# A change to a kernel

A Trainium2 kernel in Tile. Each change is traced through the code before it is run; then its result is given, and at the end why.

## The inputs

From the reference program:

~~~python
D_MODEL = 1024
BATCH = 1
SEQ = 512
DEPTH = 2
GRID_W = 64
CTX_LEN = 256
N_MOD = 9
D_FF = 2816
ALPHA = (2 * DEPTH) ** 0.25
BETA = (8 * DEPTH) ** -0.25
EPS = 1e-6
A_HEADS = 6
A_KV_HEADS = 2
HEAD_DIM = 64
ROPE_THETA = 10000.0
Q_BLOCK = 128
HY_WIDTH = 256
HY_EMB = 33
HY_BANDS = (HY_EMB - 1) // 2
HY_ORDER = 64
HY_TARGET = 1e-2
HY_FAST = 0.3
HY_SLOW = 1.5
C_HEADS = 6
C_Q_LORA = 256
C_KV_LORA = 128
C_NOPE = 64
C_ROPE = 32
C_V = 64
A_WIDTH = A_HEADS * HEAD_DIM
C_WIDTH = C_HEADS * C_V
D_MIX = A_WIDTH + HY_WIDTH + C_WIDTH
A_COLS = (A_HEADS + 2 * A_KV_HEADS) * HEAD_DIM
B_COLS = 3 * HY_WIDTH
C_COLS = C_Q_LORA + C_KV_LORA + C_ROPE
P_IN = A_COLS + B_COLS + C_COLS
kernel_name = "hybrid_parallel_gqa_hyena_mla_block"
~~~

The reference program's inputs, by name, type and shape:

~~~text
x: float32 [1, 512, 1024]
c: float32 [1, 1024]
ctx: float32 [1, 256, 1024]
c_ctx: float32 [1024]
ada_w: float32 [2, 1024, 9216]
ada_b: float32 [2, 9216]
ffn1_w_gu: float32 [2, 1024, 5632]
ffn1_w_down: float32 [2, 2816, 1024]
ffn2_w_gu: float32 [2, 1024, 5632]
ffn2_w_down: float32 [2, 2816, 1024]
ln_g: float32 [2, 3, 1024]
ln_b: float32 [2, 3, 1024]
w_in: float32 [2, 1024, 1824]
w_out: float32 [2, 1024, 1024]
a_q_norm: float32 [2, 64]
a_k_norm: float32 [2, 64]
hy_conv_w: float32 [2, 3, 768]
hy_conv_b: float32 [2, 768]
hy_f_w1: float32 [2, 33, 64]
hy_f_b1: float32 [2, 64]
hy_f_w2: float32 [2, 64, 64]
hy_f_b2: float32 [2, 64]
hy_f_w3: float32 [2, 64, 64]
hy_f_b3: float32 [2, 64]
hy_f_w4: float32 [2, 64, 512]
hy_f_freq: float32 [2, 64]
hy_bias: float32 [2, 256]
mla_q_norm: float32 [2, 256]
mla_kv_norm: float32 [2, 128]
mla_w_uq: float32 [2, 256, 576]
mla_w_ukv: float32 [2, 128, 768]
~~~

## The kernel

This version passes the check below. Parts that the changes do not touch are left out, as marked.

~~~python
import math
from contextlib import ExitStack
import numpy as np
import concourse.bass as bass
import concourse.tile as tile
from concourse import mybir
from concourse._compat import with_exitstack
from concourse.masks import make_identity
F32 = mybir.dt.float32
F32R = mybir.dt.float32r
I32 = mybir.dt.int32
AF = mybir.ActivationFunctionType
ALU = mybir.AluOpType
AX = mybir.AxisListType
PSUM = bass.MemoryType.PSUM
DRAM = bass.MemoryType.DRAM
L = 2
D = 1024
SEQ = 512
CTX = 256
NTOK = SEQ + CTX
NT = NTOK // 128
NLT = SEQ // 128
KT = D // 128
DFF = 2816
NF = DFF // 128
ALPHA = (2 * L) ** 0.25
EPS = 1e-6
PARTS = (6, 6, 4, 6)
MAGIC = 12582912.0
TWO_PI_1 = 6.28125
TWO_PI_2 = 0.0019350051879882812
TWO_PI_3 = 2.0 * math.pi - TWO_PI_1 - TWO_PI_2
U_BUFS = 18
W_BUFS = 12
RAW_BUFS = 3
TMP_BUFS = 4
class Core:
    def __init__(self, ctx, tc, a, out):
        self.tc, self.nc, self.a, self.out = tc, tc.nc, a, out
        pool = lambda name, bufs, **k: ctx.enter_context(tc.tile_pool(name=name, bufs=bufs, **k))
        self.cpool = pool("consts", 1)
        self.lpool = pool("layer", 1)
        self.hpool = pool("hid", 1)
        self.upool = pool("units", U_BUFS)
        self.wpool = pool("weights", W_BUFS)
        self.rpool = pool("raw", RAW_BUFS)
        self.tpool = pool("temps", TMP_BUFS)
        self.spool = pool("small", 8)
        self.dpool = pool("scratch", 1, space=DRAM)
        self.ppool = pool("psum", 4, space=PSUM)
        self.n = 0
        self.flip = 0
        nc = self.nc
        self.H = self.hpool.tile([128, KT, NTOK], F32R, tag="Hhi", name="Hhi")
        self.Hl = self.hpool.tile([128, KT, NTOK], F32R, tag="Hlo", name="Hlo")
        self.ident = self.const([128, 128], "ident")
        make_identity(nc, self.ident)
        self.ones = self.const([128, 128], "ones")
        nc.gpsimd.memset(self.ones, 1.0)
    def nm(self, s):
        self.n += 1
        return f"{s}_{self.n}"
    def const(self, shape, tag, dt=F32, pool=None):
        return (pool or self.cpool).tile(shape, dt, tag=tag, name=self.nm(tag))
    def unit(self, dt=F32):
        return self.upool.tile([128, 1024], dt, tag="u", name=self.nm("u"))
    def tmp(self):
        return self.tpool.tile([128, 1024], F32, tag="t", name=self.nm("t"))
    def small(self, n=32):
        return self.spool.tile([128, 32], F32, tag="s", name=self.nm("s"))[:, :n]
    def ps(self):
        return self.ppool.tile([128, 1024], F32, tag="p", name=self.nm("p"))
    def load(self, dst, src):
        self.nc.sync.dma_start(dst, src)
    def copy(self, out, in_):
        self.flip ^= 1
        if self.flip:
            self.nc.scalar.copy(out, in_)
        else:
            self.nc.vector.tensor_copy(out, in_)
    def weights(self, src, n, after=None):
        nc = self.nc
        raw = self.rpool.tile([128, 1024], F32, tag="r", name=self.nm("raw"))
        self.load(raw[:, :n], src)
        hi = self.wpool.tile([128, 1024], F32R, tag="w", name=self.nm("whi"))
        lo = self.wpool.tile([128, 1024], F32R, tag="w", name=self.nm("wlo"))
        if after is None:
            nc.scalar.copy(hi[:, :n], raw[:, :n])
        else:
            with self.tc.issue_after(after):
                nc.scalar.copy(hi[:, :n], raw[:, :n])
        nc.vector.tensor_tensor(lo[:, :n], raw[:, :n], hi[:, :n].bitcast(F32), ALU.subtract)
        return hi, lo
    def mm3(self, out, sh, sl, mh, ml, first, last):
        mm = self.nc.tensor.matmul
        mm(out, sh, mh, start=first, stop=False)
        mm(out, sh, ml, start=False, stop=False)
        return mm(out, sl, mh, start=False, stop=last)
    def split(self, hi, lo, src, scale=None):
        nc = self.nc
        if scale is None:
            nc.scalar.copy(hi, src)
            nc.vector.tensor_tensor(lo, src, hi.bitcast(F32), ALU.subtract)
        else:
            nc.scalar.activation(hi, src, AF.Copy, scale=scale)
            nc.vector.scalar_tensor_tensor(lo, src, scale, hi.bitcast(F32), ALU.mult, ALU.subtract)
    def rsqrt(self, y, v, t):
        ts, tt = self.nc.vector.tensor_scalar, self.nc.vector.tensor_tensor
        stt = self.nc.vector.scalar_tensor_tensor
        one = v.shape[-1] == 1
        def vyy(t):
            if one:
                stt(t, v, y, y, ALU.mult, ALU.mult)
            else:
                tt(t, v, y, ALU.mult)
                tt(t, t, y, ALU.mult)
# ... lines 118 to 132 left out
    def norm_stats(self, x):
        nc = self.nc
        st = self.small(24)
# ... lines 136 to 142 left out
        return r[:, 1:2], r[:, 3:4]
    def pre(self, l, j, x, kind, rescale=True):
        nc = self.nc
        rstd, nmr = self.norm_stats(x)
        hn = self.tmp()
        nc.scalar.activation(hn, x, AF.Identity, bias=nmr, scale=rstd)
        if rescale:
            nc.gpsimd.tensor_scalar(x, x, ALPHA, None, ALU.mult)
        p = self.ps()
        for k in range(KT):
            nc.tensor.transpose(p[:, 128 * k:128 * k + 128], hn[:, 128 * k:128 * k + 128], self.ident)
        h = self.tmp()
        i = 0 if j < NLT else 1
        sh, sc = self.mcol[l][kind], self.mcol[l][kind + 1]
        for k in range(KT):
            nc.scalar.activation(h[:, 128 * k:128 * k + 128], p[:, 128 * k:128 * k + 128], AF.Identity,
                                 bias=sh[:, k, i:i + 1], scale=sc[:, k, i:i + 1])
        h = h.rearrange("p (k t) -> p k t", k=KT)
        hi, lo = self.H[:, :, 128 * j:128 * j + 128], self.Hl[:, :, 128 * j:128 * j + 128]
        nc.scalar.copy(hi, h)
        nc.vector.tensor_tensor(lo, h, hi.bitcast(F32), ALU.subtract)
    def post(self, j, P, acc, c0, gate, gb):
        nc = self.nc
        t = self.tmp()
        n = D - c0
        nc.vector.tensor_tensor(t[:, :n], acc, gate[:, c0:], ALU.mult)
        nc.gpsimd.tensor_tensor(P[:, c0:], P[:, c0:], t[:, :n], ALU.add)
        rstd, nmr = self.norm_stats(P)
        nc.scalar.activation(P, P, AF.Identity, bias=nmr, scale=rstd)
        nc.gpsimd.tensor_tensor(P, P, gb[0], ALU.mult)
        nc.vector.tensor_tensor(P, P, gb[1], ALU.add)
    def gates(self, l, kind):
        g = []
        for i in range(2 if (l == 0 or kind == 2) else 1):
            t = self.unit()
            self.load(t, self.grow[l][kind][i].partition_broadcast(128))
            g.append(t)
        return g
    def gain(self, l, i):
        g, b = self.unit(), self.unit()
        self.load(g, self.a["ln_g"][l, i].partition_broadcast(128))
        self.load(b, self.a["ln_b"][l, i].partition_broadcast(128))
        return g, b
    def ada_setup(self):
        nc = self.nc
# ... lines 188 to 193 left out
        self.grow = [{k: self.dpool.tile([2, D], F32, tag=f"grow{l}{k}", name=f"grow{l}{k}") for k in (2, 5, 8)}
                     for l in range(L)]
    def ada(self, l, kind, big=False):
        nc = self.nc
        p = self.ps()
        for k in range(KT):
            w = self.unit() if big else self.rpool.tile([128, 1024], F32, tag="r", name=self.nm("adaw"))
            self.load(w, self.a["ada_w"][l, k, :, kind * D:(kind + 1) * D])
            for j in range(4):
                nc.tensor.matmul(p[32 * j:32 * j + 32, 0:256], self.cpad[:, k, :], w[:, 256 * j:256 * j + 256],
                                 start=k == 0, stop=k == KT - 1, tile_position=(0, 32 * j))
        m = self.tmp()
        self.load(m[:, 256:512], self.a["ada_b"][l, kind].unsqueeze(1).broadcast_to([4, 32, 256]))
        nc.vector.tensor_tensor(m[:, 0:256], p[:, 0:256], m[:, 256:512], ALU.add)
        if kind % 3 == 2:
            if kind != 5:
                nc.vector.tensor_scalar(m[:, 0:256], m[:, 0:256], 0.5, None, ALU.mult)
            for j in range(4):
                self.load(self.grow[l][kind][:, 256 * j:256 * j + 256], m[32 * j:32 * j + 2, 0:256])
            return
        q = self.ps()
        for h in range(2):
            nc.tensor.transpose(q[:, 128 * h:128 * h + 128], m[:, 128 * h:128 * h + 128], self.ident)
        src = q[:, 0:256].rearrange("p (h j r) -> p h j r", h=2, j=4)[:, :, :, 0:2]
        dst = self.mcol[l][kind].rearrange("p (j h) i -> p h j i", h=2)
        for h in range(2):
            nc.vector.tensor_scalar(dst[:, h], src[:, h], 1.0 if kind % 3 == 1 else 0.0, None, ALU.add)
    def ffn(self, l, s, ntok, P, fillers=()):
# ... lines 222 to 227 left out
        F = 0
        fillers = list(fillers)
        for pi, n in enumerate(PARTS):
            acts = []
            for f2 in range(0, n, 2):
                aLh, aLl = self.unit(F32R), self.unit(F32R)
                aC = None if lat_only else self.unit(F32R).rearrange("p (f s t) -> p f s t", f=2, s=2)
                wts, pc = [], None
                def lat(f):
                    gu = [self.weights(wgu[l, F + f2 + f, i], 1024) for i in range(2)]
                    wts.append(gu)
# ... lines 239 to 264 left out
            def stat(f, j):
                aLh, aLl, aC = acts[f // 2]
                if j < NLT:
                    c = 512 * (f % 2) + 128 * j
                    return aLh[:, c:c + 128], aLl[:, c:c + 128]
                c = 128 * (j - NLT)
                return aC[:, f % 2, 0, c:c + 128], aC[:, f % 2, 1, c:c + 128]
# ... lines 272 to 310 left out
            F += n
    def act(self, g, u, hi, lo, n):
        nc = self.nc
        t = self.tmp()[:, :n]
        nc.scalar.activation(t, g, AF.Silu)
        nc.vector.tensor_tensor(t, t, u, ALU.mult)
        nc.scalar.copy(hi, t)
        nc.gpsimd.tensor_tensor(lo, t, hi.bitcast(F32), ALU.subtract)
# ... lines 319 to 324 left out
        src, k = x[:33, :n], 33
# ... lines 326 to 384 left out
    def filter_setup(self):
# ... lines 386 to 392 left out
        for l, n in ((0, SEQ), (0, CTX), (1, SEQ)):
            self.spec[l, n] = self.dpool.tile([128, 2, 2 * n], F32, tag=f"spec{l}{n}", name=f"spec{l}{n}")
    def rms(self, ssq, n):
        w = ssq.shape[-1]
        v, y, t = self.small(w), self.small(w), self.small(w)
        self.nc.vector.tensor_scalar(v, ssq, 1.0 / n, EPS, ALU.mult, ALU.add)
        self.rsqrt(y, v, t)
        return y
    def head_norm(self, p, nh, dst):
        nc = self.nc
        sq = self.tmp()[:, :64 * nh]
        nc.scalar.activation(sq, p, AF.Square)
        ss = self.small(nh)
        nc.vector.tensor_reduce(ss, sq.rearrange("p (h d) -> p h d", h=nh), AX.X, ALU.add)
        r = self.rms(ss, 64)
        nc.vector.tensor_tensor(dst.rearrange("p (h d) -> p h d", h=nh), p.rearrange("p (h d) -> p h d", h=nh),
                                r.unsqueeze(2).broadcast_to([128, nh, 64]), ALU.mult)
    def rope(self, dst, src, nh, d, ct, st, t):
        gp = self.nc.gpsimd.tensor_tensor
        h2 = d // 2
        s = src.rearrange("p (h d) -> p h d", h=nh)
        tt = t.rearrange("p (h d) -> p h d", h=nh)
        bc = lambda x, n: x.unsqueeze(1).broadcast_to([128, nh, n])
        gp(tt[:, :, :h2], s[:, :, h2:], bc(st[:, :h2], h2), ALU.mult)
        gp(tt[:, :, h2:], s[:, :, :h2], bc(st[:, h2:], h2), ALU.mult)
        gp(s, s, bc(ct, d), ALU.mult)
        for x in dst:
            gp(x, s, tt, ALU.add)
# ... lines 421 to 432 left out
    def mix_setup(self):
        a = self.a
        self.ropeC = self.const([128, 2, NLT, 32], "ropeC")
        self.load(self.ropeC, a["ropeC"])
    def proj(self, l, name, nu, ku, n, toks, use):
        ws = [self.weights(self.a[name][l, i], ku * n) for i in range(nu)]
        for j in toks:
            p = self.ps()[:, :n]
            for k in range(KT):
                wh, wl = ws[k // ku]
                c = (k % ku) * n
                jj = slice(128 * j, 128 * j + 128)
                self.mm3(p, self.H[:, k, jj], self.Hl[:, k, jj], wh[:, c:c + n], wl[:, c:c + n], k == 0, k == KT - 1)
            use(j, p)
    def mix(self, l, need_ctx):
        nc, a, tc = self.nc, self.a, self.tc
        T = nc.tensor.transpose
        toks = range(NT)
        qtoks = range(NT if need_ctx else NLT)
        nq = len(qtoks)
        streams = ((0, NLT), (NLT, NT)) if need_ctx else ((0, NLT),)
        both = ((0, NLT), (NLT, NT))
        self.rope_tables(l)
        lc = lambda shape, tag, src: (lambda t: (self.load(t, src), t)[1])(self.const(shape, tag, pool=self.lpool))
        convw = lc([128, 6, 4], "convw", a["hy_conv"][l])
        dskip = lc([128, 2], "dskip", a["hy_bias"][l])
        mlag = lc([128, 3], "mlag", a["mla_g"][l])
        kL = [self.unit(F32R) for _ in range(2)]
        kC = self.unit(F32R)
        V = [self.unit() for _ in range(3)]
        Vj = lambda j, c0, c1: V[j // 2][:, 512 * (j % 2) + c0:512 * (j % 2) + c1]
        cT = [self.wpool.tile([128, 1024], F32R, tag="w", name=self.nm("ckv")) for _ in range(2)]
        kR = self.unit(F32R)
        kvt = {}
        def use_kv(j, p):
            t = self.unit()
            kvt[j] = t
            lat = j < NLT
            kn = self.tmp()
            self.head_norm(p[:, 0:128], 2, kn[:, 0:128])
            kd = t[:, 0:256].rearrange("p (h r d) -> p h r d", h=2, r=2)
            if lat:
                self.rope([kd[:, :, r] for r in range(2)], kn[:, 0:128], 2, 64, self.rtab[:, 2, j], self.rtab[:, 3, j],
                          kn[:, 128:256])
            else:
                for r in range(2):
                    nc.gpsimd.tensor_tensor(kd[:, :, r], kn[:, 0:128].rearrange("p (h d) -> p h d", h=2),
                                            self.qkg[:, 2].unsqueeze(1).broadcast_to([128, 2, 64]), ALU.mult)
            nc.scalar.copy(Vj(j, 0, 128), p[:, 128:256])
            ss = self.small(1)
            nc.scalar.activation(kn[:, 256:384], p[:, 256:384], AF.Square, accum_out=ss)
            r = self.rms(ss, 128)
            nc.scalar.activation(t[:, 256:384], p[:, 256:384], AF.Copy, scale=r)
            kr = t[:, 384:480].rearrange("p (r d) -> p r d", r=3)
            if lat:
                nc.scalar.copy(kn[:, 384:416], p[:, 384:416])
                self.rope([kr[:, r:r + 1] for r in range(3)], kn[:, 384:416], 1, 32, self.ropeC[:, 0, j],
                          self.ropeC[:, 1, j], kn[:, 416:448])
            else:
                nc.scalar.copy(kr, p[:, 384:416].unsqueeze(1).broadcast_to([128, 3, 32]))
# ... lines 493 to 527 left out
        QL = [self.unit(F32R) for _ in range(3)]
        QC = [self.unit(F32R) for _ in range(2)] if need_ctx else None
        qst = lambda QL, QC, h, j: (QL[h // 2][:, 512 * (h % 2) + 128 * j:512 * (h % 2) + 128 * j + 128] if j < NLT else
                                    QC[h // 4][:, 256 * (h % 4) + 128 * (j - NLT):256 * (h % 4) + 128 * (j - NLT) + 128])
        def stack(dst, p, odd):
            o = 64 * odd
            src, hi, lo = p[o:o + 64], dst[o:o + 64], dst[64 - o:128 - o]
            nc.scalar.copy(hi, src)
            nc.vector.tensor_tensor(lo, src, hi.bitcast(F32), ALU.subtract)
        for j0, j1 in streams:
            n = 128 * (j1 - j0)
            for hp in range(3):
                p = self.ps()[:, :n]
                for j in range(j0, j1):
                    T(p[:, 128 * (j - j0):128 * (j - j0) + 128], qtj(j)[:, 128 * hp:128 * hp + 128], self.ident)
                for r in range(2):
                    h = 2 * hp + r
                    dst = (QL[h // 2][:, 512 * (h % 2):512 * (h % 2) + 512] if j0 == 0 else
                           QC[h // 4][:, 256 * (h % 4):256 * (h % 4) + 256])
                    stack(dst, p, r)
        cqt = [self.unit() for _ in range((nq + 3) // 4)]
        cqj = lambda j: cqt[j // 4][:, 256 * (j % 4):256 * (j % 4) + 256]
        def use_cq(j, p):
            t, ss = self.tmp(), self.small(1)
            nc.scalar.activation(t[:, :256], p, AF.Square, accum_out=ss)
            r = self.rms(ss, 256)
            nc.scalar.activation(cqj(j), p, AF.Copy, scale=r)
        self.proj(l, "w_cq", 2, 4, 256, qtoks, use_cq)
        cqL = [self.wpool.tile([128, 1024], F32R, tag="w", name=self.nm("cqL")) for _ in range(2)]
        cqC = self.wpool.tile([128, 1024], F32R, tag="w", name=self.nm("cqC")) if need_ctx else None
        cqs = lambda k, j0, j1: ((cqL[0][:, 512 * k + 128 * j0:512 * k + 128 * j1],
                                  cqL[1][:, 512 * k + 128 * j0:512 * k + 128 * j1]) if j0 < NLT else
                                 (cqC[:, 256 * k + 128 * (j0 - NLT):256 * k + 128 * (j1 - NLT)],
                                  cqC[:, 512 + 256 * k + 128 * (j0 - NLT):512 + 256 * k + 128 * (j1 - NLT)]))
        for j0, j1 in streams:
            for k in range(2):
                p = self.ps()[:, :128 * (j1 - j0)]
                for j in range(j0, j1):
                    T(p[:, 128 * (j - j0):128 * (j - j0) + 128], cqj(j)[:, 128 * k:128 * k + 128], self.ident)
                hi, lo = cqs(k, j0, j1)
                self.split(hi, lo, p, mlag[:, k:k + 1])
        hyL = [self.unit() for _ in range(2)]
        hyC = self.unit() if need_ctx else None
        hys = lambda i, s: (hyL[i // 2][:, 512 * (i % 2):512 * (i % 2) + 512] if s == 0 else
                            hyC[:, 256 * i:256 * i + 256])
        for ch in range(2):
# ... lines 574 to 597 left out
        def score_a(S, h, j):
            q = qst(QL, QC, h, j)
            kv = h // 3
            for i in range(2):
                if j < NLT:
                    nc.tensor.matmul(S[:, 0:512], q, kL[i][:, 512 * kv:512 * kv + 512], start=i == 0, stop=i == 1)
                o = 512 if j < NLT else 0
                nc.tensor.matmul(S[:, o:o + 256], q, kC[:, 512 * i + 256 * kv:512 * i + 256 * kv + 256],
                                 start=i == 0, stop=i == 1)
        for hp in range(3):
# ... lines 608 to 613 left out
        for j in toks:
# ... lines 615 to 617 left out
            p = self.ps()[:, :384]
            self.mm3(p, st[0], st[1], uq2[0][:, 512:896], uq2[1][:, 512:896], True, True)
            nc.scalar.copy(Vj(j, 128, 512), p)
        CS = 96 ** -0.5
        qr = [self.unit() for _ in range((nq + 1) // 2)]
        qrj = lambda j: qr[j // 2][:, 512 * (j % 2):512 * (j % 2) + 192]
        for j in qtoks:
            p = self.ps()[:, :192]
            for i in range(2):
                for k in range(2):
                    hi, lo = cqs(k, j, j + 1)
                    nc.tensor.matmul(p, (hi, lo)[i].bitcast(F32), uqr[:, k], start=i + k == 0, stop=i + k == 2)
            if j < NLT:
                t = self.tmp()
                nc.scalar.mul(t[:, 0:192], p, CS)
                self.rope([qrj(j).rearrange("p (h d) -> p h d", h=6)], t[:, 0:192], 6, 32, self.ropeC[:, 0, j],
                          self.ropeC[:, 1, j], t[:, 192:384])
            else:
                nc.scalar.mul(qrj(j), p, CS)
        last = None
        for hp in range(3):
            QN, QR = self.unit(F32R), self.unit(F32R)
            QX = self.unit(F32R) if need_ctx else None
            KN = [self.unit(F32R) for _ in range(2)]
            KX = self.unit(F32R)
            for r in range(2):
                h = 2 * hp + r
                for s, (j0, j1) in enumerate(both):
                    n = 128 * (j1 - j0)
                    p = self.ps()[:, :n]
                    self.mm3(p, uk[0][:, 128 * h:128 * h + 128], uk[1][:, 128 * h:128 * h + 128],
                             cT[s][:, 0:n], cT[s][:, n:2 * n], True, True)
                    if s == 0:
                        self.split(KN[0][:, 512 * r:512 * r + 512], KN[1][:, 512 * r:512 * r + 512], p)
                    else:
                        self.split(KX[:, 256 * r:256 * r + 256], KX[:, 512 + 256 * r:768 + 256 * r], p)
                wq, o = (uq1, 256 * h) if h < 4 else (uq2, 256 * (h - 4))
                for s, (j0, j1) in enumerate(streams):
                    n = 128 * (j1 - j0)
                    p = self.ps()
                    for k in range(2):
                        c = o + 128 * k
                        hi, lo = cqs(k, j0, j1)
                        last = self.mm3(p[:, :n], wq[0][:, c:c + 128], wq[1][:, c:c + 128], hi, lo, k == 0, k == 1)
                    dst = QN[:, 512 * r:512 * r + 512] if s == 0 else QX[:, 256 * r:256 * r + 256]
                    nc.scalar.mul(dst, p[:, :n], CS)
                    nc.vector.scalar_tensor_tensor(dst[64:128], p[64:128, :n], CS, dst[64:128].bitcast(F32),
                                                   ALU.mult, ALU.subtract)
                    for j in range(j0, j1):
                        x = self.small(32)
                        c = 512 + 128 * (j - j0)
                        t3 = self.spool.tile([128, 96], F32, tag="q3", name=self.nm("q3"), bufs=4)
                        nc.gpsimd.tensor_copy(t3.rearrange("p (r d) -> p r d", r=3),
                                              qrj(j)[:, 32 * h:32 * h + 32].unsqueeze(1).broadcast_to([128, 3, 32]))
                        T(p[:96, c:c + 128], t3, self.ident)
                    dst = QR[:96, 512 * r:512 * r + 512] if s == 0 else QX[:96, 512 + 256 * r:768 + 256 * r]
                    nc.scalar.copy(dst, p[:96, 512:512 + n])
                    nc.vector.tensor_tensor(dst[32:64], p[32:64, 512:512 + n], dst[32:64].bitcast(F32), ALU.subtract)
            def score_c(S, h, j):
                r = h % 2
                if j < NLT:
# ... lines 679 to 684 left out
                for i in range(2):
                    if j < NLT:
                        nc.tensor.matmul(S[:, 0:512], qn, KN[i][:, 512 * r:512 * r + 512], start=i == 0, stop=False)
                    nc.tensor.matmul(S[:, o:o + 256], qn, KX[:, 512 * i + 256 * r:512 * i + 256 * r + 256],
                                     start=i == 0, stop=False)
                if j < NLT:
                    nc.tensor.matmul(S[:, 0:512], qr_, kR[:96, 0:512], start=False, stop=True)
                nc.tensor.matmul(S[:, o:o + 256], qr_, kR[:96, 512:768], start=False, stop=True)
            ev = self.attend(score_c, lambda h, j: Vj(j, 128 + 64 * h, 192 + 64 * h), 2 * hp, qtoks, 5 + hp)
            if hp == 1:
                self.after = ev
    def attend(self, score, vals, h0, qtoks, kt):
        nc = self.nc
        o = self.ps()
        for j in qtoks:
            keys = range(NT) if j < NLT else range(NLT, NT)
            n = 128 * len(keys)
            pts = []
            for r in range(2):
                S = self.ps()
                score(S, h0 + r, j)
                st = self.small(3)
                nc.vector.tensor_reduce(st[:, 0:1], S[:, :n], AX.X, ALU.max, negate=True)
                P = self.tmp()
                e = nc.scalar.activation(P[:, :n], S[:, :n], AF.Exp, bias=st[:, 0:1], accum_out=st[:, 1:2])
                nc.vector.reciprocal(st[:, 2:3], st[:, 1:2])
                nc.gpsimd.tensor_scalar(P[:, :n], P[:, :n], st[:, 2:3], None, ALU.mult)
                p = self.ps()
                for i in range(len(keys)):
                    nc.tensor.transpose(p[:, 128 * i:128 * i + 128], P[:, 128 * i:128 * i + 128], self.ident)
                PT = self.tmp()
                self.copy(PT[:, :n], p[:, :n])
                pts.append(PT)
            for i, k in enumerate(keys):
                for r in range(2):
                    nc.tensor.matmul(o[64 * r:64 * r + 64, 128 * j:128 * j + 128], vals(h0 + r, k),
                                     pts[r][:, 128 * i:128 * i + 128], start=i == 0, stop=i == len(keys) - 1,
                                     tile_position=(0, 64 * r))
        n = 128 * len(qtoks)
        self.split(self.H[:, kt, :n], self.Hl[:, kt, :n], o[:, :n])
        return e.ins
    def hyena(self, l, hys, dskip, streams):
        nc, a = self.nc, self.a
        for s, (j0, j1) in enumerate(streams):
            nt = j1 - j0
            n = 128 * nt
            uT = self.unit()
            p = self.ps()
            for j in range(nt):
                for c in range(2):
                    nc.tensor.transpose(p[:, 256 * j + 128 * c:256 * j + 128 * c + 128],
                                        hys(c, s)[:, 128 * j:128 * j + 128], self.ident)
            self.copy(uT[:, :256 * nt], p[:, :256 * nt])
            tb, U = [], []
            r = 1024 // n
            for i in range(2):
                us = []
                for q in range((nt * n + 1023) // 1024):
                    u = self.unit()
                    m = min(r, nt)
                    self.load(u.rearrange("p (m k) -> p m k", k=n)[:, :m],
                              a[f"hy_t{n}"][i, r * q:r * q + m].rearrange("m p k -> p m k"))
                    us.append(u)
                tb.append(us)
            at = lambda i, t, c, w: tb[i][(t * n + c) // 1024][:, (t * n + c) % 1024:(t * n + c) % 1024 + w]
            for i in range(2):
                p = self.ps()
                for k in range(nt):
                    for t in range(nt):
                        nc.tensor.matmul(p[:, 256 * k:256 * k + 256], at(i, t, 128 * k, 128),
                                         uT[:, 256 * t:256 * t + 256], start=t == 0, stop=t == nt - 1)
                U.append(p)
            w = 256 * nt
            G = self.unit(), self.unit()
            for i in range(2):
                self.load(G[i][:, :w], self.spec[l, n][:, i])
            Y = self.unit(), self.unit()
            t = self.tmp()
            tt = nc.vector.tensor_tensor
            tt(Y[0][:, :w], U[0][:, :w], G[0][:, :w], ALU.mult)
            tt(Y[1][:, :w], U[0][:, :w], G[1][:, :w], ALU.mult)
            tt(t[:, :w], U[1][:, :w], G[1][:, :w], ALU.mult)
            nc.gpsimd.tensor_tensor(Y[0][:, :w], Y[0][:, :w], t[:, :w], ALU.subtract)
            t = self.tmp()
            tt(t[:, :w], U[1][:, :w], G[0][:, :w], ALU.mult)
            nc.gpsimd.tensor_tensor(Y[1][:, :w], Y[1][:, :w], t[:, :w], ALU.add)
            for c in range(2):
                p = self.ps()[:, :n]
                for k in range(nt):
                    for i in range(2):
                        nc.tensor.matmul(p, Y[i][:, 256 * k + 128 * c:256 * k + 128 * c + 128], at(i, k, 0, n),
                                         start=k + i == 0, stop=k == nt - 1 and i == 1)
                y = self.tmp()[:, :n]
                nc.vector.scalar_tensor_tensor(y, hys(c, s), dskip[:, c:c + 1], p, ALU.mult, ALU.add)
                nc.gpsimd.tensor_tensor(y, y, hys(2 + c, s), ALU.mult)
                self.split(self.H[:, 3 + c, 128 * j0:128 * j1], self.Hl[:, 3 + c, 128 * j0:128 * j1], y)
    def mix_out(self, l, ntok):
# ... lines 782 to 785 left out
        P = [self.unit() for _ in range(ntok)]
        for j in range(ntok):
            self.load(P[j], self.xs[l][128 * j:128 * j + 128])
            nc.gpsimd.tensor_scalar(P[j], P[j], ALPHA, None, ALU.mult)
        acc = [self.ps() for _ in range(ntok // 2)]
        for kp in range(4):
            wh, wl = self.weights(w[l, kp, 0], 1024, after=self.after)
            for g in range(2):
                k = 2 * kp + g
                for j in range(ntok):
                    jj = slice(128 * j, 128 * j + 128)
                    self.mm3(acc[j // 2][:, 512 * (j % 2):512 * (j % 2) + 512], self.H[:, k, jj], self.Hl[:, k, jj],
                             wh[:, 512 * g:512 * g + 512], wl[:, 512 * g:512 * g + 512], k == 0, k == KT - 1)
        for q in range(ntok // 2):
            t = self.tmp()
            nc.vector.tensor_tensor(t.rearrange("p (j c) -> p j c", j=2), acc[q].rearrange("p (j c) -> p j c", j=2),
                                    gate[0 if 2 * q < NLT else 1][:, 0:512].unsqueeze(1).broadcast_to([128, 2, 512]),
                                    ALU.mult)
            for r in range(2):
                x = P[2 * q + r][:, 0:512]
                nc.gpsimd.tensor_tensor(x, x, t[:, 512 * r:512 * r + 512], ALU.add)
        ws = [self.weights(w[l, kp, 1], 1024, after=self.after) for kp in range(4)]
        for j in range(ntok):
            p = self.ps()[:, :512]
            jj = slice(128 * j, 128 * j + 128)
            for k in range(KT):
                wh, wl = ws[k // 2]
                c = 512 * (k % 2)
                self.mm3(p, self.H[:, k, jj], self.Hl[:, k, jj], wh[:, c:c + 512], wl[:, c:c + 512], k == 0, k == KT - 1)
            self.post(j, P[j], p, 512, gate[0 if j < NLT else 1], gb)
            yield j, P
    def run(self):
        nc = self.nc
        self.ada_setup()
        self.filter_setup()
        self.mix_setup()
        self.xs = [self.dpool.tile([NTOK, D], F32, tag=f"xs{l}", name=f"xs{l}") for l in range(L)]
        for k in (0, 1):
            self.ada(0, k, big=True)
        P = [self.unit() for _ in range(NT)]
        for j in range(NT):
            self.load(P[j], self.a["x_all"][128 * j:128 * j + 128])
            self.pre(0, j, P[j], 0)
        self.ada(0, 2)
        self.filters(0, SEQ, 0)
        self.filters(0, CTX, SEQ)
        self.filters(1, SEQ, 0)
        for l in range(L):
            last = l == L - 1
            fill = [lambda k=k: self.ada(l, k) for k in (3, 4, 5)]
            for j in self.ffn(l, 1, NT, P, fill):
                self.load(self.xs[l][128 * j:128 * j + 128], P[j])
                self.pre(l, j, P[j], 3, rescale=False)
            del P
            self.mix(l, not last)
            for k in (6, 7, 8):
                self.ada(l, k)
            n = NLT if last else NT
            for j, P in self.mix_out(l, n):
                self.pre(l, j, P[j], 6)
            fill = [lambda k=k: self.ada(l + 1, k) for k in (0, 1, 2)] if not last else []
            for j in self.ffn(l, 2, n, P, fill):
                if last:
                    self.load(self.out[128 * j:128 * j + 128], P[j])
                else:
                    self.pre(l + 1, j, P[j], 0)
@with_exitstack
def backbone_kernel(ctx: ExitStack, tc: tile.TileContext, a, out):
    Core(ctx, tc, a, out).run()
def _tables():
    f = np.float32
    def rope(rot):
        rows = SEQ // 64
        row = np.repeat(np.arange(rows, dtype=f), 64)
        col = np.tile(np.arange(64, dtype=f), rows)
        nf = rot // 4
        inv = (f(10000.0) ** (-np.arange(nf, dtype=f) / f(nf))).astype(f)
        ang = np.concatenate([row[:, None] * inv, col[:, None] * inv], -1).astype(f)
        c, s = np.cos(ang).astype(f), np.sin(ang).astype(f)
        t = np.stack([np.concatenate([c, c], -1), np.concatenate([-s, s], -1)])
        return np.ascontiguousarray(t.reshape(2, NLT, 128, rot).transpose(2, 0, 1, 3))
    out = {"ropeA": rope(64), "ropeC": rope(32)}
    z, dec = [], []
    deltas = np.abs(np.linspace(math.log(1e-2) / 1.5, math.log(1e-2) / 0.3, 256, dtype=f))
    for n in (SEQ, CTX):
        t = np.linspace(0.0, 1.0, n, dtype=f)[:, None]
        w = (f(2.0 * math.pi) * np.arange(n, dtype=f)[:, None] / f(n)).astype(f)
        fr = np.linspace(1e-4, 15, 16, dtype=f)[None, :]
        z.append(np.concatenate([t, np.cos(fr * w), -np.sin(fr * w)], -1).astype(f).T)
        dec.append(np.exp(-t * deltas).astype(f).reshape(n // 128, 128, 256))
        k = np.arange(n, dtype=np.float64)
        a1 = np.pi * np.outer(2 * k + 1, 2 * k + 1) / (4 * n)
        a2 = np.pi * np.outer(k, 2 * k + 1) / (2 * n)
        for name, ang in ((f"hy_t{n}", a1), (f"hy_ft{n}", a2)):
            out[name] = np.stack([np.cos(ang), np.sin(ang)]).astype(f).reshape(2, n // 128, 128, n)
    out["hy_z"] = np.concatenate(z, 1)
    out["hy_decay"] = np.concatenate(dec, 0)
    return out
def kernel(**inputs):
# ... lines 885 to 926 left out
    aps = {k: nc.dram_tensor(f"in_{k}", v.shape, mybir.dt.from_np(v.dtype), kind="ExternalInput").ap()
           for k, v in arr.items()}
    out = nc.dram_tensor("out_x", (SEQ, D), F32, kind="ExternalOutput").ap()
# ... lines 930 to 934 left out
~~~

## The check

Each version is built for the chip and then run in the instruction-level simulator with its race detector on. The run must end, and the outputs must be finite and agree with the reference within bounds. A version can fail by a data race, a semaphore race, a deadlock, NaN or inf, wrong values, a read of memory that it has not written, or a refusal by the build. The simulator fills memory that was never written with NaN and refuses most reads of bytes that still belong to an earlier tile. Tile gives a tile its slot at its first write; tiles of one tag take their slots in the order in which the code first writes them, while other ready work may be reordered; a deadlock over slots is found when the kernel is built.

## Change 1, to the kernel above

~~~diff
--- before.py
+++ after.py
@@ -1,3 +1,4 @@
+import heapq
 import math
 from contextlib import ExitStack
 import numpy as np
@@ -35,9 +36,226 @@
 W_BUFS = 12
 RAW_BUFS = 3
 TMP_BUFS = 4
+S_BUFS = 12
+class Recorder:
+    WRITES = ("out", "accum_out")
+    LAT = {"same": 130.0, "cross": 180.0, "dma": 2000.0}
+    def __init__(self, nc):
+        self.nc = nc
+        self.ops = []
+        self.touch, self.first = {}, {}
+        self.pools = {}
+        for e in ("tensor", "vector", "scalar", "gpsimd", "sync"):
+            setattr(self, e, _Engine(self, e))
+    def tile(self, pool, shape, dt, tag, name, bufs):
+        t = pool.tile(shape, dt, tag=tag, name=name, bufs=bufs)
+        ap = t[:]
+        self.pools[ap.tensor.name] = (pool.name if hasattr(pool, "name") else id(pool), tag, bufs)
+        return t
+    @staticmethod
+    def region(x):
+        name, pat, off = x.tensor.name, list(x.ap), x.offset
+        if x.space == DRAM:
+            g, quads, rows = 1024, 1, pat
+        else:
+            row = 1
+            for d in x.tensor.shape[1:]:
+                row *= d
+            p0, off = divmod(off, row)
+            g = 512 if x.space == PSUM else 16
+            quads, rows = 0, pat[1:]
+            for q in range(p0 // 32, (p0 + pat[0][1] - 1) // 32 + 1):
+                quads |= 1 << q
+            if x.space == PSUM:
+                quads = 15
+        runs = [off]
+        tail = 1
+        for st, n in sorted((tuple(r) for r in rows), key=lambda r: -abs(r[0])):
+            if st == tail or st <= g and n > 1:
+                tail = max(tail, st * (n - 1) + tail) if st != tail else st * n
+            else:
+                runs = [r + st * i for r in runs for i in range(n if st else 1)]
+        bits = 0
+        for r in runs:
+            a, b = r // g, (r + tail - 1) // g
+            bits |= ((1 << (b - a + 1)) - 1) << a
+        return name, bits, quads
+    def record(self, eng, method, args, kw):
+        reads, writes = [], []
+        for i, x in enumerate(args):
+            if isinstance(x, bass.AP):
+                (writes if i == 0 else reads).append(x)
+        for k, x in kw.items():
+            if isinstance(x, bass.AP):
+                (writes if k in self.WRITES else reads).append(x)
+        if method == "matmul" and not kw.get("start"):
+            reads.append(writes[0])
+        n = len(self.ops)
+        deps, tiles = set(), set()
+        for acc, wr in ((reads, False), (writes, True)):
+            for x in acc:
+                name, bits, quads = self.region(x)
+                if x.space == DRAM and str(name).startswith("in_"):
+                    continue
+                tiles.add(name)
+                f = self.first.setdefault(name, n)
+                if f != n:
+                    deps.add(f)
+                log = self.touch.setdefault(name, [])
+                keep = []
+                for e in log:
+                    m, w, b, q = e
+                    if (wr or w) and b & bits and q & quads and m != n:
+                        deps.add(m)
+                    if wr and w | True and (b & ~bits) == 0 and (q & ~quads) == 0 and m != n:
+                        continue
+                    keep.append(e)
+                keep.append((n, wr, bits, quads))
+                self.touch[name] = keep
+        self.ops.append((eng, method, args, kw, deps, tiles, self.cost(eng, method, args, kw)))
+    @staticmethod
+    def cost(eng, method, args, kw):
+        out = args[0]
+        n = 1
+        for d in out.shape[1:]:
+            n *= d
+        if eng == "sync":
+            b = 4 * n * out.shape[0]
+            return 60.0 + b / 340.0
+        if eng == "tensor":
+            if method == "transpose":
+                return 110.0
+            f = 4.0 if args[1].dtype == F32 else 1.0
+            if f == 4.0 and args[1].shape[-1] <= 64:
+                f *= args[1].shape[-1] / 128.0
+            if f == 1.0 and n < 256:
+                f = 4.0
+            return 3.0 + f * n / 2.4
+        ins = [x for x in args[1:] if isinstance(x, bass.AP)]
+        psum = any(x.space == PSUM for x in ins)
+        for x in ins:
+            m = 1
+            for d in x.shape[1:]:
+                m *= d
+            n = max(n, m)
+        if eng == "scalar":
+            small = sum(isinstance(kw.get(k), bass.AP) for k in ("bias", "scale", "accum_out"))
+            return (90.0 if not psum else 52.0) + 93.0 * small + 0.833 * n
+        if eng == "gpsimd":
+            return 150.0 + (3.5 if method == "tensor_scalar" else 1.0 if method == "tensor_copy" else 2.2) * n
+        if method == "reciprocal":
+            return 65.0 + 6.3 * n
+        fast = method in ("tensor_scalar", "tensor_copy", "memset") and not psum
+        return 68.0 + (0.52 if fast else 1.04) * n
+    def order(self):
+        ops = self.ops
+        N = len(ops)
+        succ = [[] for _ in range(N)]
+        need = [0] * N
+        for n, op in enumerate(ops):
+            need[n] = len(op[4])
+            for m in op[4]:
+                succ[m].append(n)
+        left, first = {}, {}
+        queue = {}
+        for n, op in enumerate(ops):
+            for t in op[5]:
+                left[t] = left.get(t, 0) + 1
+                if t not in first:
+                    first[t] = n
+                    if t in self.pools:
+                        queue.setdefault(self.pools[t], []).append(t)
+        opens = [[] for _ in range(N)]
+        turn, free, freed = {}, {}, {}
+        for tag, ts in queue.items():
+            if len(ts) > tag[2]:
+                turn[tag] = 0
+                free[tag] = [0.0] * tag[2]
+                for t in ts:
+                    opens[first[t]].append((tag, t))
+        rank = {t: i for ts in queue.values() for i, t in enumerate(ts)}
+        ends = {}
+        ready = [0.0] * N
+        when = {e: 0.0 for e in ("tensor", "vector", "scalar", "gpsimd", "sync")}
+        future = {e: [] for e in when}
+        avail = {e: [] for e in when}
+        parked = {}
+        res = []
+        def offer(n):
+            t0 = ready[n]
+            for tag, t in opens[n]:
+                if turn[tag] != rank[t] or not free[tag]:
+                    parked.setdefault(tag, []).append(n)
+                    return
+                t0 = max(t0, free[tag][0])
+            heapq.heappush(future[ops[n][0]], (t0, n))
+        for n in range(N):
+            if not need[n]:
+                offer(n)
+        while len(res) < N:
+            best = None
+            for e in when:
+                while future[e] and future[e][0][0] <= when[e]:
+                    heapq.heappush(avail[e], heapq.heappop(future[e])[1])
+                if avail[e]:
+                    t0 = when[e]
+                elif future[e]:
+                    t0 = future[e][0][0]
+                else:
+                    continue
+                if best is None or t0 < best[0]:
+                    best = (t0, e)
+            t0, e = best
+            when[e] = t0
+            while future[e] and future[e][0][0] <= t0:
+                heapq.heappush(avail[e], heapq.heappop(future[e])[1])
+            n = heapq.heappop(avail[e])
+            lost = [tag for tag, t in opens[n] if turn[tag] != rank[t] or not free[tag] or free[tag][0] > t0]
+            if lost:
+                offer(n)
+                if not any(n in v for v in parked.values()) and all(free[tag][0] <= t0 for tag, _ in opens[n]):
+                    raise AssertionError("slot")
+                continue
+            wake = []
+            for tag, t in opens[n]:
+                heapq.heappop(free[tag])
+                turn[tag] += 1
+                wake.append(tag)
+            res.append(n)
+            end = t0 + ops[n][6]
+            when[e] = end
+            done = end + (self.LAT["dma"] if e == "sync" else 0.0)
+            for m in succ[n]:
+                lat = 0.0 if e == "tensor" == ops[m][0] else self.LAT["same" if e == ops[m][0] else "cross"]
+                ready[m] = max(ready[m], done + lat)
+                need[m] -= 1
+                if not need[m]:
+                    offer(m)
+            for t in ops[n][5]:
+                left[t] -= 1
+                ends[t] = max(ends.get(t, 0.0), done)
+                if not left[t] and t in self.pools and self.pools[t] in free:
+                    tag = self.pools[t]
+                    heapq.heappush(free[tag], ends[t] + self.LAT["cross"])
+                    wake.append(tag)
+            for tag in wake:
+                for m in parked.pop(tag, ()):
+                    offer(m)
+        self.end = max(when.values())
+        return res
+    def issue(self):
+        for n in self.order():
+            eng, method, args, kw = self.ops[n][:4]
+            getattr(getattr(self.nc, eng), method)(*args, **kw)
+class _Engine:
+    def __init__(self, rec, eng):
+        self._rec, self._eng = rec, eng
+    def __getattr__(self, method):
+        return lambda *a, **k: self._rec.record(self._eng, method, a, k)
 class Core:
     def __init__(self, ctx, tc, a, out):
-        self.tc, self.nc, self.a, self.out = tc, tc.nc, a, out
+        self.tc, self.a, self.out = tc, a, out
+        self.nc = Recorder(tc.nc)
         pool = lambda name, bufs, **k: ctx.enter_context(tc.tile_pool(name=name, bufs=bufs, **k))
         self.cpool = pool("consts", 1)
         self.lpool = pool("layer", 1)
@@ -46,31 +264,30 @@
         self.wpool = pool("weights", W_BUFS)
         self.rpool = pool("raw", RAW_BUFS)
         self.tpool = pool("temps", TMP_BUFS)
-        self.spool = pool("small", 8)
+        self.spool = pool("small", S_BUFS)
         self.dpool = pool("scratch", 1, space=DRAM)
         self.ppool = pool("psum", 4, space=PSUM)
         self.n = 0
         self.flip = 0
-        nc = self.nc
         self.H = self.hpool.tile([128, KT, NTOK], F32R, tag="Hhi", name="Hhi")
         self.Hl = self.hpool.tile([128, KT, NTOK], F32R, tag="Hlo", name="Hlo")
         self.ident = self.const([128, 128], "ident")
-        make_identity(nc, self.ident)
+        make_identity(tc.nc, self.ident)
         self.ones = self.const([128, 128], "ones")
-        nc.gpsimd.memset(self.ones, 1.0)
+        tc.nc.gpsimd.memset(self.ones, 1.0)
     def nm(self, s):
         self.n += 1
         return f"{s}_{self.n}"
     def const(self, shape, tag, dt=F32, pool=None):
-        return (pool or self.cpool).tile(shape, dt, tag=tag, name=self.nm(tag))
+        return self.nc.tile(pool or self.cpool, shape, dt, tag, self.nm(tag), 1)
     def unit(self, dt=F32):
-        return self.upool.tile([128, 1024], dt, tag="u", name=self.nm("u"))
+        return self.nc.tile(self.upool, [128, 1024], dt, "u", self.nm("u"), U_BUFS)
     def tmp(self):
-        return self.tpool.tile([128, 1024], F32, tag="t", name=self.nm("t"))
+        return self.nc.tile(self.tpool, [128, 1024], F32, "t", self.nm("t"), TMP_BUFS)
     def small(self, n=32):
-        return self.spool.tile([128, 32], F32, tag="s", name=self.nm("s"))[:, :n]
+        return self.nc.tile(self.spool, [128, 32], F32, "s", self.nm("s"), S_BUFS)[:, :n]
     def ps(self):
-        return self.ppool.tile([128, 1024], F32, tag="p", name=self.nm("p"))
+        return self.nc.tile(self.ppool, [128, 1024], F32, "p", self.nm("p"), 4)
     def load(self, dst, src):
         self.nc.sync.dma_start(dst, src)
     def copy(self, out, in_):
@@ -79,24 +296,20 @@
             self.nc.scalar.copy(out, in_)
         else:
             self.nc.vector.tensor_copy(out, in_)
-    def weights(self, src, n, after=None):
-        nc = self.nc
-        raw = self.rpool.tile([128, 1024], F32, tag="r", name=self.nm("raw"))
+    def weights(self, src, n):
+        nc = self.nc
+        raw = self.nc.tile(self.rpool, [128, 1024], F32, "r", self.nm("raw"), RAW_BUFS)
         self.load(raw[:, :n], src)
-        hi = self.wpool.tile([128, 1024], F32R, tag="w", name=self.nm("whi"))
-        lo = self.wpool.tile([128, 1024], F32R, tag="w", name=self.nm("wlo"))
-        if after is None:
-            nc.scalar.copy(hi[:, :n], raw[:, :n])
-        else:
-            with self.tc.issue_after(after):
-                nc.scalar.copy(hi[:, :n], raw[:, :n])
+        hi = self.nc.tile(self.wpool, [128, 1024], F32R, "w", self.nm("whi"), W_BUFS)
+        lo = self.nc.tile(self.wpool, [128, 1024], F32R, "w", self.nm("wlo"), W_BUFS)
+        nc.scalar.copy(hi[:, :n], raw[:, :n])
         nc.vector.tensor_tensor(lo[:, :n], raw[:, :n], hi[:, :n].bitcast(F32), ALU.subtract)
         return hi, lo
     def mm3(self, out, sh, sl, mh, ml, first, last):
         mm = self.nc.tensor.matmul
         mm(out, sh, mh, start=first, stop=False)
         mm(out, sh, ml, start=False, stop=False)
-        return mm(out, sl, mh, start=False, stop=last)
+        mm(out, sl, mh, start=False, stop=last)
     def split(self, hi, lo, src, scale=None):
         nc = self.nc
         if scale is None:
@@ -197,7 +410,7 @@
         nc = self.nc
         p = self.ps()
         for k in range(KT):
-            w = self.unit() if big else self.rpool.tile([128, 1024], F32, tag="r", name=self.nm("adaw"))
+            w = self.unit() if big else self.nc.tile(self.rpool, [128, 1024], F32, "r", self.nm("adaw"), RAW_BUFS)
             self.load(w, self.a["ada_w"][l, k, :, kind * D:(kind + 1) * D])
             for j in range(4):
                 nc.tensor.matmul(p[32 * j:32 * j + 32, 0:256], self.cpad[:, k, :], w[:, 256 * j:256 * j + 256],
@@ -461,7 +674,7 @@
         kC = self.unit(F32R)
         V = [self.unit() for _ in range(3)]
         Vj = lambda j, c0, c1: V[j // 2][:, 512 * (j % 2) + c0:512 * (j % 2) + c1]
-        cT = [self.wpool.tile([128, 1024], F32R, tag="w", name=self.nm("ckv")) for _ in range(2)]
+        cT = [self.nc.tile(self.wpool, [128, 1024], F32R, "w", self.nm("ckv"), W_BUFS) for _ in range(2)]
         kR = self.unit(F32R)
         kvt = {}
         def use_kv(j, p):
@@ -553,8 +766,8 @@
             r = self.rms(ss, 256)
             nc.scalar.activation(cqj(j), p, AF.Copy, scale=r)
         self.proj(l, "w_cq", 2, 4, 256, qtoks, use_cq)
-        cqL = [self.wpool.tile([128, 1024], F32R, tag="w", name=self.nm("cqL")) for _ in range(2)]
-        cqC = self.wpool.tile([128, 1024], F32R, tag="w", name=self.nm("cqC")) if need_ctx else None
+        cqL = [self.nc.tile(self.wpool, [128, 1024], F32R, "w", self.nm("cqL"), W_BUFS) for _ in range(2)]
+        cqC = self.nc.tile(self.wpool, [128, 1024], F32R, "w", self.nm("cqC"), W_BUFS) if need_ctx else None
         cqs = lambda k, j0, j1: ((cqL[0][:, 512 * k + 128 * j0:512 * k + 128 * j1],
                                   cqL[1][:, 512 * k + 128 * j0:512 * k + 128 * j1]) if j0 < NLT else
                                  (cqC[:, 256 * k + 128 * (j0 - NLT):256 * k + 128 * (j1 - NLT)],
@@ -634,7 +847,6 @@
                           self.ropeC[:, 1, j], t[:, 192:384])
             else:
                 nc.scalar.mul(qrj(j), p, CS)
-        last = None
         for hp in range(3):
             QN, QR = self.unit(F32R), self.unit(F32R)
             QX = self.unit(F32R) if need_ctx else None
@@ -658,15 +870,14 @@
                     for k in range(2):
                         c = o + 128 * k
                         hi, lo = cqs(k, j0, j1)
-                        last = self.mm3(p[:, :n], wq[0][:, c:c + 128], wq[1][:, c:c + 128], hi, lo, k == 0, k == 1)
+                        self.mm3(p[:, :n], wq[0][:, c:c + 128], wq[1][:, c:c + 128], hi, lo, k == 0, k == 1)
                     dst = QN[:, 512 * r:512 * r + 512] if s == 0 else QX[:, 256 * r:256 * r + 256]
                     nc.scalar.mul(dst, p[:, :n], CS)
                     nc.vector.scalar_tensor_tensor(dst[64:128], p[64:128, :n], CS, dst[64:128].bitcast(F32),
                                                    ALU.mult, ALU.subtract)
                     for j in range(j0, j1):
-                        x = self.small(32)
                         c = 512 + 128 * (j - j0)
-                        t3 = self.spool.tile([128, 96], F32, tag="q3", name=self.nm("q3"), bufs=4)
+                        t3 = self.nc.tile(self.spool, [128, 96], F32, "q3", self.nm("q3"), 4)
                         nc.gpsimd.tensor_copy(t3.rearrange("p (r d) -> p r d", r=3),
                                               qrj(j)[:, 32 * h:32 * h + 32].unsqueeze(1).broadcast_to([128, 3, 32]))
                         T(p[:96, c:c + 128], t3, self.ident)
@@ -690,9 +901,7 @@
                 if j < NLT:
                     nc.tensor.matmul(S[:, 0:512], qr_, kR[:96, 0:512], start=False, stop=True)
                 nc.tensor.matmul(S[:, o:o + 256], qr_, kR[:96, 512:768], start=False, stop=True)
-            ev = self.attend(score_c, lambda h, j: Vj(j, 128 + 64 * h, 192 + 64 * h), 2 * hp, qtoks, 5 + hp)
-            if hp == 1:
-                self.after = ev
+            self.attend(score_c, lambda h, j: Vj(j, 128 + 64 * h, 192 + 64 * h), 2 * hp, qtoks, 5 + hp)
     def attend(self, score, vals, h0, qtoks, kt):
         nc = self.nc
         o = self.ps()
@@ -706,7 +915,7 @@
                 st = self.small(3)
                 nc.vector.tensor_reduce(st[:, 0:1], S[:, :n], AX.X, ALU.max, negate=True)
                 P = self.tmp()
-                e = nc.scalar.activation(P[:, :n], S[:, :n], AF.Exp, bias=st[:, 0:1], accum_out=st[:, 1:2])
+                nc.scalar.activation(P[:, :n], S[:, :n], AF.Exp, bias=st[:, 0:1], accum_out=st[:, 1:2])
                 nc.vector.reciprocal(st[:, 2:3], st[:, 1:2])
                 nc.gpsimd.tensor_scalar(P[:, :n], P[:, :n], st[:, 2:3], None, ALU.mult)
                 p = self.ps()
@@ -722,7 +931,6 @@
                                      tile_position=(0, 64 * r))
         n = 128 * len(qtoks)
         self.split(self.H[:, kt, :n], self.Hl[:, kt, :n], o[:, :n])
-        return e.ins
     def hyena(self, l, hys, dskip, streams):
         nc, a = self.nc, self.a
         for s, (j0, j1) in enumerate(streams):
@@ -789,7 +997,7 @@
             nc.gpsimd.tensor_scalar(P[j], P[j], ALPHA, None, ALU.mult)
         acc = [self.ps() for _ in range(ntok // 2)]
         for kp in range(4):
-            wh, wl = self.weights(w[l, kp, 0], 1024, after=self.after)
+            wh, wl = self.weights(w[l, kp, 0], 1024)
             for g in range(2):
                 k = 2 * kp + g
                 for j in range(ntok):
@@ -804,7 +1012,7 @@
             for r in range(2):
                 x = P[2 * q + r][:, 0:512]
                 nc.gpsimd.tensor_tensor(x, x, t[:, 512 * r:512 * r + 512], ALU.add)
-        ws = [self.weights(w[l, kp, 1], 1024, after=self.after) for kp in range(4)]
+        ws = [self.weights(w[l, kp, 1], 1024) for kp in range(4)]
         for j in range(ntok):
             p = self.ps()[:, :512]
             jj = slice(128 * j, 128 * j + 128)
@@ -851,7 +1059,10 @@
                     self.pre(l + 1, j, P[j], 0)
 @with_exitstack
 def backbone_kernel(ctx: ExitStack, tc: tile.TileContext, a, out):
-    Core(ctx, tc, a, out).run()
+    core = Core(ctx, tc, a, out)
+    core.run()
+    with tc.manual_schedule():
+        core.nc.issue()
 def _tables():
     f = np.float32
     def rope(rot):
~~~

### Trace

1. The hunks in order.
 - `import heapq` is added.
 - `S_BUFS = 12` and `Recorder` are added: `tile`, `region`, `record`, `cost`, `order`, `issue`, and `_Engine`.
 - `Core.__init__` makes `self.nc` a Recorder; tag "s" goes from 8 to 12 slots; `make_identity` and the `ones` memset use the real `tc.nc`.
 - `const`, `unit`, `tmp`, `small`, `ps`, the raw, weight, `adaw`, `ckv`, `cqL`, `cqC` and `q3` tiles go through `Recorder.tile` with their old tags and counts.
 - `after`, `issue_after`, `ev`, `e.ins` and `last` in `mix` go; `x = self.small(32)`, which nothing used, goes.
 - `backbone_kernel` runs the recording, then issues it inside `tc.manual_schedule()`.

2. Names. `weights` loses `after`; the printed callers in `mix_out` drop it as well, and `attend` returns nothing while its caller no longer binds a result. `mm3` returns nothing and its one printed user of the result is changed. `last` in `run` is a separate local. `make_identity(tc.nc, self.ident)` writes `ident` directly, ahead of every recorded instruction, so no recorded read precedes it.

3. Does the recorder see every operand? It keeps only `isinstance(x, bass.AP)`. Whole tiles are passed bare, as in `self.load(P[j], ...)` and `nc.scalar.activation(hn, x, ...)`. Tiles are used with `.rearrange`, `.shape`, `.bitcast` and slicing like an access pattern, but `tile` itself takes `t[:]` before reading `.tensor.name`. Whether a bare tile is an AP is behaviour of the builder that no printed line settles; if it were not, `P[j]`'s load would carry no dependence and `pre` could be placed first. This stays an open risk, not a finding.

4. Reads and writes. Argument 0 and `accum_out` are writes; `bias`, `scale`, positional scalars and the remaining operands are reads. In `attend`'s Exp, `P` and `st[:,1:2]` are writes, and S and `st[:,0:1]` reads. A matmul without `start` also reads its output. For in-place operations such as `gp(s, s, ...)`, s occurs both ways; entries with `m == n` are excluded, so no operation depends on itself.

5. `region`, by hand. `h[:, 128:256]` in a 1024-wide SBUF tile has offset 128 and rows [[1,128]]: tail becomes 128, granules 8 to 15. A `kd[:, :, r]` pattern [[128,2],[1,64]] exceeds g = 16 for the outer step, so runs are [off, off+128], each of tail 64. In PSUM, [[128,2],[1,128]] has st = 128 ≤ 512, giving tail 129, then max(129, 127+129) = 256, which covers both pieces. A broadcast step 0 sorts last and leaves tail alone. Partition 64 of a 1024-wide tile gives offset 65536, and `divmod` gives p0 = 64, quadrants 2 and 3. Every approximation found is outward.

6. Can pruning the log lose an edge? A write covering an old entry drops it, but `deps.add(m)` ran just before, since `wr` is true. Any later access overlapping the dropped bits overlaps the new write, so the order is transitive. A granule covered only in part behaves the same way, because both tests use the same bits. Reads never drop anything. No lost edge here.

7. PSUM accumulation. The Trainium skill's PSUM page states that a starting matmul clears written-bits over its whole 2 KiB bank on the quadrants touched. Reordering starts inside a bank would therefore matter. For PSUM, g = 512 fp32 equals one bank and `quads = 15`, so all writes to one bank chain in program order. In `attend`, the o matmuls for j = 0, r = 0, then r = 1, through j = 3 stay in their old sequence; in `ada`, the four column tiles of one bank do too. `Y`, `acc` and `S` groups on separate banks may interleave, which the bits permit.

8. DRAM. `in_` inputs are skipped; they are never written. `xs`, `grow` and `spec` are kept in `touch`, at 1024 elements. The store to `xs[l]` row 0 covers block 0 onward; `mix_out`'s load of the same rows overlaps and depends on it. The scratch names do not start with `in_`.

9. Slots. Each tile's accesses depend on its first (`deps.add(f)`), so the opener is issued first. `turn[tag] != rank[t]` keeps openers of a tag in program order, and a slot returns only when `left[t]` reaches 0, meaning every accessor is issued. With 4 "t" slots, the fifth temp's opener is parked until one of the earlier four is spent. First trip: `free` holds four 0.0 entries; each opener pops one. The issued order thus meets the rule that Tile assigns slots at first writes.

10. Can `order` park everything, leaving `best` as None? Consider the earliest unissued operation: its dependences are all earlier and issued, and every earlier tile of its tag is open, so its turn has come. It lacks a slot only if plain program order itself would hold all of them. Printed high marks: `attend` needs per query block P and PT twice, at most two of them live at once of the 4 "t", and o, S, p within 4 PSUM slots; `mix_out` holds three `acc`, then releases them before the per-token `ps()`. Its second weights take 8 of 12. Those fit. The holds inside `ffn` and `mix`'s unseen part are left out and are not judged.

11. The `lost` branch. An operation whose slot is not yet free goes back through `offer`: either parked or pushed at `free[tag][0] > t0`. The assertion needs it unparked with all slots free at t0, but then nothing would have been lost. An operation opening "t" and "s" together (the Square in `use_cq`) is parked under the first tag that fails and re-offered on wake. Each wake follows a pop or a freeing. This closes.

12. Engine rules and space. `issue` replays the same methods and arguments on the same engines, so no operand changes memory. Growth is 4 × 128 B = 512 B per partition for "s"; the rest of the constants are left out, so no total can be formed. Removing `issue_after` removes only an ordering preference; data edges on `hi` and `raw` come from the tile accesses. Semaphores are still generated from accesses in issue order, and the reorder respects every edge found.

13. Weighing. The left-out lines of `ada_setup`, `ffn`, `filters`, `norm_stats` and others also run through the recorder, and an unusual operand form there cannot be excluded. Among printed lines no lost dependence, bank conflict or slot cycle was found. The riskiest new access is the reordered PSUM accumulation, closed by `g = 512 if x.space == PSUM else 16` with `quads = 15`. The residual doubt is the AP test of step 3, which would show as unwritten reads, and slot holding in unseen code. The forecast is a pass.

Verdict before the run: it passes the check (chance of passing: 77 in 100).

### Result

The version passed the check.

## Why change 1 passed

A near version deadlocked:

~~~text
DeadlockException: Deadlock detected!
Tile p_110_211 (needed by I-4037, InstMatmult from kernel.py::247) is waiting for a slot of tag 'p' of pool 'psum' (bufs=4); all of that tag's slots are held by p_105_206, p_198_299, p_206_307, p_208_309.
If the tiles on a line above must be live at the same time, raise bufs= for their tag or give some of them another tag.
  line 1139, in kernel: with tile.TileContext(nc) as tc:
~~~

From that version to this one:

~~~diff
--- before.py
+++ after.py
@@ -44,5 +44,5 @@
         self.nc = nc
         self.ops = []
-        self.touch = {}
+        self.touch, self.first = {}, {}
         self.pools = {}
         for e in ("tensor", "vector", "scalar", "gpsimd", "sync"):
@@ -92,6 +92,5 @@
             reads.append(writes[0])
         n = len(self.ops)
-        deps = set()
-        tiles = set()
+        deps, tiles = set(), set()
         for acc, wr in ((reads, False), (writes, True)):
             for x in acc:
@@ -100,4 +99,7 @@
                     continue
                 tiles.add(name)
+                f = self.first.setdefault(name, n)
+                if f != n:
+                    deps.add(f)
                 log = self.touch.setdefault(name, [])
                 keep = []
~~~

The easiest place to break is slot order. `order()` models a slot as taken by the first operation of a tile in program order (`first[t] = n`, `opens[first[t]]`), while Tile, by the stated check, gives the slot at the first write in issued order. The two agree only if that operation is issued before every other one on the tile.

Overlap edges do not ensure this. `region` works per bank in PSUM (`g = 512`), and a `ps()` tile is 1024 wide, so two banks. An operation on the second bank shares no bits with an opener on the first. The lines `f = self.first.setdefault(name, n)` and `deps.add(f)` make every later access depend on the opener. With `turn[tag] != rank[t]`, tiles of tag 'p' then open in program order, at most four at once.

The near version lacks exactly these lines. Its message shows the result: `p_110_211` waits while the slots are held by `p_105_206` and by three tiles with later numbers, `p_198_299`, `p_206_307`, `p_208_309`. Likely those later tiles were first written by operations other than their openers, which the model charged no slot. The message does not name those writes. The build found the deadlock, so that version gave no program. The rule comes from the code and the stated slot check.

On a chip. No chip run of this version is shown, and a pass in the simulator leaves that open.

The trace in hindsight. Step 9 decided it: it quotes `deps.add(f)`, states that the opener goes first, and joins this to the `turn` test; step 10 then rests on it for freedom from deadlock. Step 13 nevertheless ranks PSUM accumulation as the riskiest access, whereas the near run broke on slots. Step 7 has a slip: it lists `Y` among groups on separate PSUM banks, but `Y = self.unit(), self.unit()` is a pair of SBUF tiles, and the PSUM tiles of `hyena` are `U` and `p`; its argument on banks does not depend on that name. Step 1 also says that `small` keeps its old count, although its own line before gives tag "s" 12 slots in place of 8. No step on which the verdict rests is false. The doubt of step 3, whether a bare tile counts as `bass.AP`, is settled only so far as this run goes: no missing order was reported. The doubts over `ffn` and the unseen part of `mix` in step 10 are settled for the build: no slot cycle was found. Steps 10, 12 and 13 set aside left-out lines.

To carry over. When a kernel records its operations and reissues them in a new order under Tile, check that every access to a tile depends on the operation that the scheduler counts as opening its slot, including accesses to another bank of the same tile.
